# A change to a kernel

A Trainium2 kernel in Tile for eight cores. Each change is traced through the code before it is run; then its result is given, and at the end why.

## The inputs

From the reference program:

~~~python
D_MODEL = 1024
BATCH = 1
SEQ = 1024
DEPTH = 1
CTX_LEN = 256
GRID_W = 64
EPS = 1e-6
N_MOD = 6
MLA_HEADS = 8
Q_LORA = 256
KV_LORA = 128
QK_NOPE = 128
QK_ROPE = 64
V_DIM = 128
ROPE_THETA = 10000.0
ATTN_SCALE = (QK_NOPE + QK_ROPE) ** -0.5
Q_BLOCK = 128
D_INNER = 2 * D_MODEL
SSD_HEADDIM = 64
SSD_HEADS = D_INNER // SSD_HEADDIM
SSD_GROUPS = 4
HEADS_PER_GROUP = SSD_HEADS // SSD_GROUPS
D_STATE = 128
CONV_W = 5
CONV_DIM = D_INNER + 2 * SSD_GROUPS * D_STATE
CHUNK = 128
D_FF = -(-8 * D_MODEL // (3 * 256)) * 256
IN_SIZES = (Q_LORA, KV_LORA, QK_ROPE, D_INNER, CONV_DIM, 2 * SSD_HEADS, 2 * D_MODEL)
D_IN_PROJ = sum(IN_SIZES)
kernel_name = "hybrid_mla_ssd_dit_layer"
_first_inputs = setup_float32
_narrow_inputs = setup_float32
~~~

The reference program's inputs, by name, type and shape, before any split over the cores:

~~~text
x: bfloat16 [1, 1024, 1024]
c: bfloat16 [1, 1024]
ctx: bfloat16 [1, 256, 1024]
c_ctx: bfloat16 [1024]
w_ada: bfloat16 [1, 1024, 6144]
b_ada: bfloat16 [1, 6144]
w_norm_mix: bfloat16 [1, 1024]
w_in: bfloat16 [1, 1024, 7680]
w_q_norm: bfloat16 [1, 256]
w_uq: bfloat16 [1, 256, 1536]
w_kv_norm: bfloat16 [1, 128]
w_ukv: bfloat16 [1, 128, 2048]
conv_w: bfloat16 [1, 5, 3072]
conv_b: bfloat16 [1, 3072]
dt_bias: bfloat16 [1, 2, 32]
a_log: bfloat16 [1, 2, 32]
d_skip: bfloat16 [1, 32]
w_ssd_norm: bfloat16 [1, 2048]
w_o_mla: bfloat16 [1, 1024, 1024]
w_o_ssd: bfloat16 [1, 2048, 1024]
w_out: bfloat16 [1, 1024, 1024]
w_norm_ffn: bfloat16 [1, 1024]
w_ffn_in: bfloat16 [1, 1024, 5632]
w_ffn_down: bfloat16 [1, 2816, 1024]
w_norm_final: bfloat16 [1024]
~~~

## The kernel

This version passes the check below. Parts that the changes do not touch are left out, as marked.

~~~python
from contextlib import ExitStack
import numpy as np
import concourse.bass as bass
from concourse import mybir
F16 = mybir.dt.float16
BF = mybir.dt.bfloat16
F32 = mybir.dt.float32
AF = mybir.ActivationFunctionType
ALU = mybir.AluOpType
EPS = 1e-6
ASC = float(192 ** -0.5)
P = 128
# ... lines 13 to 20 stand in the diff
def _tables():
    t = np.arange(1024)
    freqs = 10000.0 ** (-np.arange(16) / 16.0)
# ... lines 24 to 31 left out
    sel = np.zeros((64, 8, 8), np.float32)
# ... lines 33 to 37 left out
    tri = np.zeros((128, 5, 128), np.float32)
# ... lines 39 to 44 left out
def kernel(tc, ins, outs):
# ... lines 46 to 50 left out
    sel_d = nc.inline_tensor(sel_np.astype(np.float16), name="selt")
    tri_d = nc.inline_tensor(tri_np.astype(np.float16), name="trih")
    tri_f = nc.inline_tensor(tri_np[:, 0:3].copy(), name="trif")
    x, ctx = ins["x"][0], ins["ctx"][0]
    w_in = ins["w_in"][0].rearrange("(k p) c -> p k c", p=P)
    pid = nc.partition_id()
    V, S, G, T = nc.vector, nc.scalar, nc.gpsimd, nc.tensor
    chain = []
    def load(dst, src, depth=3):
        i = nc.sync.dma_start(out=dst, in_=src)
        if len(chain) >= depth:
            tc.add_manual_dep(i.ins, chain[-depth].ins.name,
                              mybir.DependencyInfo(mybir.DependencyClass.Sync, mybir.DependencyReason.DATA),
                              reason="throttle")
        chain.append(i)
# ... lines 66 to 71 stand in the diff
            return pp.tile([P, 512], F32, name="mm", bufs=3)
        def tp(dt=F16):
            return pp.tile([P, 1024], dt, name="tp", bufs=2)
# ... lines 75 to 90 stand in the diff
        load(prm[55:60], cw[:, bass.ds(pid // 2 + 16, 1)])
# ... lines 92 to 167 stand in the diff
        pa = pool.tile([P, 8, 128], F16, name="pa")
# ... lines 169 to 175 stand in the diff
            pt = tp(BF)
            T.transpose(pt[:, 0:67], prm[:], identb[0:67, 0:67])
            pr = pool.tile([P, 67], F32, name="pr")
# ... lines 179 to 201 stand in the diff
                r = pool.tile([P, 16], F32, name="rstd", bufs=4)
                V.tensor_scalar(r[:np_, 0:n], ss, 1.0 / dim, EPS, ALU.mult, ALU.add)
                G.tensor_tensor(out=r[:np_, 0:n], in0=r[:np_, 0:n], in1=nhalf[:np_, 0:n], op=ALU.pow)
                return r
            def sumsq(src, acc, eng, np_=P, w=1024):
                j = pool.tile([P, 1024], BF, name="junk_" + eng, bufs=1)
                if eng == "S":
                    S.activation(j[:np_, 0:w], src, AF.Square, accum_out=acc)
                else:
                    V.scalar_tensor_tensor(out=j[:np_, 0:w], in0=src, scalar=1.0, in1=src, op0=ALU.mult,
                                           op1=ALU.mult, accum_out=acc)
# ... lines 213 to 221 left out
            hTo = pool.tile([P, 8, 160], F16, name="hTo")
            for q in range(2):
                pt = tp()
                for k in range(4):
                    kk = 4 * q + k
                    T.transpose(pt[:, k * 160:k * 160 + 128], xno[:, kk * 128:(kk + 1) * 128], ident)
                    T.transpose(pt[:, k * 160 + 128:(k + 1) * 160], xnc[:, kk * 128:(kk + 1) * 128], tri[0:32, 0, 0:32])
                for k in range(4):
                    kk = 4 * q + k
                    V.tensor_scalar(hTo[:, kk, 0:128], pt[:, k * 160:k * 160 + 128], s1[:, 0, kk:kk + 1],
# ... lines 232 to 237 stand in the diff
            pc = mm()
            for k in range(8):
                T.matmul(pc[0:32, 256:512], lhsT=hTo[:, k, 128:160], rhs=wm[:, k, 256:512], start=(k == 0), stop=(k == 7))
            lo = A.tile([P, 512], F32, name="lo")
            V.tensor_copy(lo[:], po[:])
            lc = A.tile([32, 512], F32, name="lc")
            S.copy(lc[:, 256:512], pc[0:32, 256:512])
# ... lines 245 to 265 left out
            V.tensor_tensor(out=ln[:, 416:448], in0=rt[:, 1], in1=rt[:, 2], op=ALU.add)
            pt = tp()
            for j in range(4):
                T.transpose(pt[:, j * 128:(j + 1) * 128], ln[:, j * 128:(j + 1) * 128], ident)
            for j in range(2):
                T.transpose(pt[:, 512 + j * 32:544 + j * 32], lnc[:, 256 + j * 128:384 + j * 128], tri[0:32, 0, 0:32])
            V.tensor_scalar(ag_s[:, 0:128], pt[:, 0:128], pr[:, 38:39], None, ALU.mult)
            V.tensor_scalar(ag_s[:, 128:256], pt[:, 128:256], pr[:, 39:40], None, ALU.mult)
            S.activation(ag_s[:, 256:384], pt[:, 256:384], AF.Copy, scale=pr[:, 40:41])
# ... lines 275 to 310 stand in the diff
                    col = 45 + 2 * k + tl if tl < 2 else (55 + k if tl == 2 else 60 + k)
                    G.tensor_scalar(cdiag[:, tl * 5 + k], ident, pr[:, col:col + 1], 1.0, ALU.mult, ALU.mult)
            uT = A.tile([P, 4, 1288], F16, name="uT", tag="wu")
            V.memset(uT[:, :, 0:2], 0.0)
            V.memset(uT[:, :, 1026:1030], 0.0)
            V.memset(uT[:, :, 1286:1288], 0.0)
# ... lines 317 to 337 stand in the diff
                    if tl == 3 and t0 == 1024:
                        continue
                    ps = mm()
                    for k in range(5):
                        T.matmul(ps[:, 0:n], lhsT=cdiag[:, tl * 5 + k], rhs=uT[:, tl, t0 + off - 2 + k:t0 + off - 2 + k + n],
                                 start=(k == 0), stop=(k == 4))
                    S.activation(xc[:, tl, t0:t0 + n], ps[:, 0:n], AF.Silu, bias=pr[:, 41 + tl:42 + tl])
                for j in range(t0 // 128, (t0 + n) // 128):
                    pt = tp()
# ... lines 347 to 366 stand in the diff
            V.tensor_copy(agc[:, 0].rearrange("p (r t) -> p r t", r=8), ag[:, :, 384:416])
            V.tensor_copy(agc[:, 1].rearrange("p (r t) -> p r t", r=8), ag[:, :, 544:576])
            dps = mm()
            for j in range(10):
                lhs = ag[64:128, j, 416:544] if j < 8 else agc[64:128, 1, (j - 8) * 128:(j - 7) * 128]
                T.matmul(dps[:, j * 8:(j + 1) * 8], lhsT=lhs, rhs=sel[64:128, :], start=True, stop=True)
            dt = pool.tile([P, 10, 8], F32, name="dt")
            V.tensor_tensor(out=dt[:], in0=dps[:, 0:80].rearrange("p (a b) -> p a b", b=8),
                            in1=dtb[:].unsqueeze(1).to_broadcast([P, 10, 8]), op=ALU.add)
# ... lines 376 to 394 left out
            dof = pool.tile([P, 2, 10, 4], F32, name="dof")
            dst_ = pool.tile([P, 2, 10, 4], F32, name="dstt")
# ... lines 397 to 399 left out
            S.activation(dst_[:].rearrange("p d c h -> p (d c h)"), tot[:], AF.Exp)
            for d in range(2):
                V.tensor_tensor(out=dst_[:, d], in0=dst_[:, d], in1=dt[:, :, 4 * d:4 * d + 4], op=ALU.mult)
            adh = pool.tile([P, 2, 10, 4], F16, name="adh")
            V.tensor_copy(adh[:], ad[:])
            def xs_b(j):
                return xtk[:, j, 0:256].rearrange("p (h q) -> p h q", h=4)
# ... lines 407 to 415 stand in the diff
            H = B2.tile([P, 9, 2, 256], BF, name="H")
            ords = [[8, 9, 0, 1, 2, 3, 4, 5, 6], [9, 8, 7, 6, 5, 4, 3, 2, 1]]
            for d in range(2):
                V.tensor_copy(H[:, 0, d], st[:, ords[d][0], d])
# ... lines 420 to 436 stand in the diff
                n = 512 if i < 2 else 256
                T.matmul(ps[:, 0:n], lhsT=wukv[:, 0:128], rhs=rhs, start=True, stop=True)
                V.tensor_copy(kT[:, i * 512:i * 512 + n], ps[:, 0:n])
            for i in range(3):
                ps = mm()
                js = range(4 * i, min(4 * i + 4, 10))
                for a, j in enumerate(js):
                    lhs = ag[:, j, 256:384] if j < 8 else agc[:, 0, (j - 8) * 128:(j - 7) * 128]
# ... lines 445 to 449 left out
            for i in range(2):
                rq = [ag[:, 4 * i:4 * i + 4, 0:128], ag[:, 4 * i:4 * i + 4, 128:256]]
                ps = mm()
                for k in range(2):
                    T.matmul(ps[:], lhsT=wuq[:, k, 0:128], rhs=rq[k], start=(k == 0), stop=(k == 1))
                S.copy(qT[:, i * 512:(i + 1) * 512], ps[:])
                pa1 = mm()
                for k in range(2):
                    T.matmul(pa1[0:64], lhsT=wuq[:, k, 128:192], rhs=rq[k], start=(k == 0), stop=(k == 1))
                pa2 = mm()
                for k in range(2):
                    T.matmul(pa2[0:64], lhsT=wsw[:, k], rhs=rq[k], start=(k == 0), stop=(k == 1))
                sl = slice(i * 512, (i + 1) * 512)
                t1 = B2.tile([64, 512], F32, name="rq1", bufs=1)
# ... lines 464 to 470 stand in the diff
                    n = 512 if i < 2 else 256
                    T.matmul(sp[:, i * 512:i * 512 + n], lhsT=qT[:, qt * 128:(qt + 1) * 128],
                             rhs=kT[:, i * 512:i * 512 + n], start=True, stop=False)
                    T.matmul(sp[:, i * 512:i * 512 + n], lhsT=qrT[:, qt * 128:(qt + 1) * 128],
                             rhs=krT[:, i * 512:i * 512 + n], start=False, stop=True)
                mx = B2.tile([P, 4], F32, name="mx", bufs=2)
                V.reduce_max(out=mx[:, 0:1], in_=sp[:, 0:1280], axis=mybir.AxisListType.X)
                V.tensor_scalar(mx[:, 1:2], mx[:, 0:1], -ASC, None, ALU.mult)
                pe = B2.tile([P, 1280], F16, name="pe", bufs=2)
                S.activation(pe[:], sp[:, 0:1280], AF.Exp, bias=mx[:, 1:2], scale=ASC, accum_out=mx[:, 2:3])
                V.reciprocal(mx[:, 3:4], mx[:, 2:3])
                peT = B2.tile([P, 10, P], F16, name="peT", bufs=2)
                for a, b in ((0, 8), (8, 10)):
# ... lines 484 to 490 stand in the diff
                yq = B2.tile([P, P], F16, name="yq", bufs=2)
                V.tensor_scalar(yq[:], ps[:, 0:128], mx[:, 3:4], None, ALU.mult)
                pt = tp()
                T.transpose(pt[:, 0:128], yq[:], ident)
                V.tensor_copy(pa_s[:, qt], pt[:, 0:128])
            sq = pool.tile([P, 8], F32, name="sq")
            def ssd(j):
                gp = mm()
                T.matmul(gp[:, 0:128], lhsT=xc[:, 2, j * 128:(j + 1) * 128], rhs=xc[:, 3, j * 128:(j + 1) * 128],
                         start=True, stop=True)
# ... lines 501 to 512 stand in the diff
                    for h in range(4):
                        T.matmul(dp[:, h * 128:(h + 1) * 128], lhsT=lw[:, h], rhs=tri[:, 1 + d], start=True, stop=True)
                    e = B2.tile([P, 4, P], BF, name="e", bufs=2)
                    S.activation(e[:].rearrange("p a b -> p (a b)"), dp[:], AF.Exp)
                    m = B2.tile([P, 4, P], BF, name="m", bufs=4)
                    V.tensor_tensor(out=m[:], in0=e[:], in1=gm[:, d].unsqueeze(1).to_broadcast([P, 4, P]), op=ALU.mult)
                    mt.append(m)
                yo = mm()
# ... lines 521 to 546 stand in the diff
                for i in range(2):
                    T.transpose(pt[:, i * 128:(i + 1) * 128], yb[:, i * 128:(i + 1) * 128], identb[:])
# ... lines 549 to 577 stand in the diff
        mix = C.tile([P, 1024], F16, name="mix")
        for hf in range(2):
            c0 = hf * 512
            ps = mm()
            for k in range(8):
                T.matmul(ps[:], lhsT=pa[:, k], rhs=wom_c[k // 4][:, k % 4, c0:c0 + 512], start=(k == 0), stop=(k == 7))
            tm = C.tile([P, 512], F32, name="tm", bufs=2)
            V.tensor_tensor(out=tm[:], in0=ps[:], in1=gt[:, c0:c0 + 512], op=ALU.mult)
            ps = mm()
            for k in range(16):
                T.matmul(ps[:], lhsT=pb[:, k // 2, (k % 2) * 128:(k % 2 + 1) * 128],
                         rhs=wos_c[k // 4][:, k % 4, c0:c0 + 512], start=(k == 0), stop=(k == 15))
            ts_ = C.tile([P, 512], F32, name="ts_", bufs=2)
# ... lines 591 to 605 stand in the diff
            T.transpose(pt[:, k * 128:(k + 1) * 128], mix[:, k * 128:(k + 1) * 128], ident)
        V.tensor_copy(mixT[:].rearrange("p a b -> p (a b)"), pt[:])
        x1 = C.tile([P, 1024], F32, name="x1")
        ss3 = C.tile([P, 4], F32, name="ss3")
        for hf in range(2):
            c0 = hf * 512
            ps = mm()
# ... lines 613 to 615 left out
            V.tensor_tensor(out=x1[:, c0:c0 + 512], in0=x1[:, c0:c0 + 512], in1=xo[:, c0:c0 + 512], op=ALU.add)
            sumsq(x1[:, c0:c0 + 512], ss3[:, hf:hf + 1], "S", w=512)
        V.tensor_tensor(out=ss3[:, 2:3], in0=ss3[:, 0:1], in1=ss3[:, 1:2], op=ALU.add)
        r3 = rstd_of(ss3[:, 2:3], 1, 1024)
        xn2 = C.tile([P, 1024], F16, name="xn2")
        V.tensor_scalar(xn2[:], x1[:], r3[:, 0:1], None, ALU.mult)
        h2T = C.tile([P, 8, P], F16, name="h2T")
        pt = tp()
# ... lines 624 to 630 stand in the diff
        def down(aT, k0, n):
            for i in range(n):
                k = k0 + i
                for hf in range(2):
                    T.matmul(yp[:, hf * 512:(hf + 1) * 512], lhsT=aT[:, i],
                             rhs=wfd_c[k // 4][:, k % 4, hf * 512:(hf + 1) * 512], start=(k == 0), stop=(k == 21))
        for j in range(6):
            n = 512 if j < 5 else 256
            gp, up = mm(), mm()
            for k in range(8):
                T.matmul(gp[:, 0:n], lhsT=h2T[:, k], rhs=wfi_c[j][0][:, k], start=(k == 0), stop=(k == 7))
            for k in range(8):
                T.matmul(up[:, 0:n], lhsT=h2T[:, k], rhs=wfi_c[j][1][:, k], start=(k == 0), stop=(k == 7))
            sg = C.tile([P, 512], F32, name="sg", bufs=2)
            S.activation(sg[:, 0:n], gp[:, 0:n], AF.Silu)
            ac = C.tile([P, 512], BF, name="ac", bufs=2)
            V.tensor_tensor(out=ac[:, 0:n], in0=sg[:, 0:n], in1=up[:, 0:n], op=ALU.mult)
            pt = tp(BF)
            m = n // 128
            for i in range(m):
                T.transpose(pt[:, i * 128:(i + 1) * 128], ac[:, i * 128:(i + 1) * 128], identb[:])
            aT = C.tile([P, 4, P], BF, name="aT", bufs=3)
            V.tensor_copy(aT[:, 0:m].rearrange("p a b -> p (a b)"), pt[:, 0:n])
            pend.append((aT, 4 * j, m))
            if len(pend) > 1:
# ... lines 656 to 662 stand in the diff
            c0 = hf * 512
            V.tensor_tensor(out=x2[:, c0:c0 + 512], in0=yp[:, c0:c0 + 512], in1=grow[1][:, c0:c0 + 512], op=ALU.mult)
            V.tensor_tensor(out=x2[:, c0:c0 + 512], in0=x2[:, c0:c0 + 512], in1=x1[:, c0:c0 + 512], op=ALU.add)
            sumsq(x2[:, c0:c0 + 512], ss4[:, hf:hf + 1], "S", w=512)
# ... lines 667 to 673 stand in the diff
~~~

## The check

Each version is built for the chip and then run in the instruction-level simulator with its race detector on. The run must end, and the outputs must be finite and agree with the reference within bounds. A version can fail by a data race, a semaphore race, a deadlock, NaN or inf, wrong values, a read of memory that it has not written, or a refusal by the build. The simulator fills memory that was never written with NaN and refuses most reads of bytes that still belong to an earlier tile. Tile gives a tile its slot at its first write; tiles of one tag take their slots in the order in which the code first writes them, while other ready work may be reordered; a deadlock over slots is found when the kernel is built.

## Change 1, to the kernel above

~~~diff
--- before.py
+++ after.py
@@ -13,8 +13,6 @@
 def input_shard_spec():
     ax = ("core_a", "core_b", "hbm")
     return {
-        "w_ada": (None, None, ax),
-        "b_ada": (None, ax),
         "w_uq": (None, None, ax),
         "w_ukv": (None, None, ax),
     }
@@ -66,6 +64,7 @@
         return i
     with tc.sbuf_pool(name="sb", bufs=1) as pool, tc.psum_pool(name="ps", bufs=1) as pp, ExitStack() as es:
         B = es.enter_context(tc.sbuf_pool(name="sbB", bufs=1))
+        W = es.enter_context(tc.sbuf_pool(name="sbW", bufs=1))
         esA = ExitStack()
         A = esA.enter_context(tc.sbuf_pool(name="sbA", bufs=1))
         def mm():
@@ -75,16 +74,23 @@
         prm = A.tile([67, P], BF, name="prm")
         def row(v):
             return v.rearrange("(a p) -> a p", p=P)
+        tri = pool.tile([P, 5, P], F16, name="tri")
+        G.dma_start(out=tri[:], in_=tri_d[:])
         S.dma_start(out=prm[0:8], in_=row(ins["c"][0]))
         S.dma_start(out=prm[8:16], in_=row(ins["c_ctx"]))
         S.dma_start(out=prm[16:24], in_=row(ins["w_norm_mix"][0]))
         S.dma_start(out=prm[24:32], in_=row(ins["w_norm_ffn"][0]))
-        S.dma_start(out=prm[32:38], in_=row(ins["b_ada"][0]))
         S.dma_start(out=prm[38:40], in_=row(ins["w_q_norm"][0]))
         S.dma_start(out=prm[40:41], in_=row(ins["w_kv_norm"][0]))
+        ba = row(ins["b_ada"][0])
+        wa_d = ins["w_ada"][0].rearrange("(k p) c -> p k c", p=P)
+        wada1 = A.tile([P, 8, 256], BF, name="wada1")
+        load(wada1[:, 0:4], wa_d[:, 0:4, bass.ds(pid * 256, 256)])
+        load(prm[32:34], ba[bass.ds(pid * 2, 2)])
+        load(prm[34:38], ba[bass.ds(pid * 4 + 16, 4)])
         cb = row(ins["conv_b"][0])
         cw = ins["conv_w"][0].rearrange("k (a p) -> k a p", p=P)
-        xb = load(prm[41:43], cb[bass.ds(pid * 2, 2)])
+        load(prm[41:43], cb[bass.ds(pid * 2, 2)])
         load(prm[43:44], cb[bass.ds(pid // 2 + 16, 1)])
         load(prm[44:45], cb[bass.ds(pid // 2 + 20, 1)])
         load(prm[45:55], cw[:, bass.ds(pid * 2, 2)])
@@ -92,76 +98,46 @@
         load(prm[60:65], cw[:, bass.ds(pid // 2 + 20, 1)])
         load(prm[65:67], row(ins["w_ssd_norm"][0])[bass.ds(pid * 2, 2)])
         chain.clear()
-        tri = pool.tile([P, 5, P], F16, name="tri")
-        G.dma_start(out=tri[:], in_=tri_d[:])
+        xo = pool.tile([P, 1024], BF, name="xo")
+        load(xo[:], x[bass.ds(pid * 128, 128), :])
+        load(wada1[:, 4:8], wa_d[:, 4:8, bass.ds(pid * 256, 256)])
+        xco = pool.tile([32, 1024], BF, name="xco")
+        load(xco[:], ctx[bass.ds(pid * 32, 32), :])
+        ident = tri[:, 0]
         trif = pool.tile([P, 3, P], F32, name="trif")
         G.dma_start(out=trif[:], in_=tri_f[:])
-        ident = tri[:, 0]
         identb = pool.tile([P, P], BF, name="identb")
         V.tensor_copy(identb[:], ident)
-        xo = pool.tile([P, 1024], BF, name="xo")
-        load(xo[:], x[bass.ds(pid * 128, 128), :])
-        xco = pool.tile([32, 1024], BF, name="xco")
-        load(xco[:], ctx[bass.ds(pid * 32, 32), :])
-        wada = A.tile([P, 8, 768], BF, name="wada", tag="wu")
-        wa_d = ins["w_ada"][0].rearrange("(k p) c -> p k c", p=P)
-        for k in range(0, 8, 2):
-            load(wada[:, k:k + 2], wa_d[:, k:k + 2])
-        xt = []
-        for j in range(10):
-            t = A.tile([P, 1024], BF, name="xt", bufs=5)
-            src = x[j * 128:(j + 1) * 128, :] if j < 8 else ctx[(j - 8) * 128:(j - 7) * 128, :]
-            if j < 8:
-                load(t[:], src)
-            else:
-                load(t[:], src)
-            xt.append(t)
-            if j == 3:
-                wm = A.tile([P, 8, 512], BF, name="wm", tag="g8", bufs=3)
-                load(wm[:, 0:4, 0:448], w_in[:, 0:4, 0:448])
-                load(wm[:, 4:8, 0:448], w_in[:, 4:8, 0:448])
-                load(wm[:, :, 448:512], w_in[:, :, 5568:5632])
-        sel = pool.tile([P, 8], F16, name="sel")
-        load(sel[64:128, :], sel_d[:, bass.ds(pid, 1), :])
         ropo = A.tile([P, 64], F32, name="ropo")
         load(ropo[:], rope_tok_d[bass.ds(pid * 128, 128), :])
+        wm = A.tile([P, 8, 512], BF, name="wm")
+        load(wm[:, 0:4, 0:448], w_in[:, 0:4, 0:448])
+        load(wm[:, 4:8, 0:448], w_in[:, 4:8, 0:448])
+        load(wm[:, :, 448:512], w_in[:, :, 5568:5632])
         wxb = A.tile([P, 8, 512], BF, name="wxb")
         load(wxb[:, :, 0:256], w_in[:, :, bass.ds(pid * 256 + 2496, 256)])
         load(wxb[:, :, 256:384], w_in[:, :, bass.ds((pid // 2) * 128 + 4544, 128)])
         load(wxb[:, :, 384:512], w_in[:, :, bass.ds((pid // 2) * 128 + 5056, 128)])
-        wz = A.tile([P, 8, 256], BF, name="wz")
-        load(wz[:], w_in[:, :, bass.ds(pid * 256 + 448, 256)])
-        wuq = pool.tile([P, 2, 192], BF, name="wuq")
-        load(wuq[:], ins["w_uq"][0].rearrange("(k p) c -> p k c", p=P))
-        wukv = pool.tile([P, 256], BF, name="wukv")
-        load(wukv[:], ins["w_ukv"][0])
-        dtb = pool.tile([P, 8], BF, name="dtb")
-        load(dtb[:].rearrange("p (d h) -> p d h", d=2),
-             ins["dt_bias"][0][:, bass.ds(pid * 4, 4)].partition_broadcast(P))
-        alog = pool.tile([P, 8], BF, name="alog")
-        load(alog[:].rearrange("p (d h) -> p d h", d=2),
-             ins["a_log"][0][:, bass.ds(pid * 4, 4)].partition_broadcast(P))
-        dsk = pool.tile([P, 4], BF, name="dsk")
-        load(dsk[:], ins["d_skip"][0][bass.ds(pid * 4, 4)].partition_broadcast(P))
         wom = ins["w_o_mla"][0].rearrange("(k p) c -> p k c", p=P)
         wos = ins["w_o_ssd"][0].rearrange("(k p) c -> p k c", p=P)
         wo = ins["w_out"][0].rearrange("(k p) c -> p k c", p=P)
         wfi = ins["w_ffn_in"][0].rearrange("(k p) c -> p k c", p=P)
         wfd = ins["w_ffn_down"][0].rearrange("(k p) c -> p k c", p=P)
-        def ring(a, b):
-            t = W.tile([P, 4096], BF, name="ring", bufs=7)
+        def ring(pl, n, a, b):
+            t = pl.tile([P, 4096], BF, name="ring" + str(n), bufs=n)
             return t[:, 0:a * b].rearrange("p (a b) -> p a b", a=a)
-        def ring_load(src, a, b):
-            t = ring(a, b)
+        def ring_load(pl, n, src, a, b):
+            t = ring(pl, n, a, b)
             load(t, src, depth=2)
             return t
-        wg_c = []
-        for j in range(4):
-            t = A.tile([P, 8, 512], BF, name="wg", tag="g8", bufs=3)
-            load(t[:], w_in[:, :, 5632 + j * 512:5632 + (j + 1) * 512], depth=2)
-            wg_c.append(t)
-        mod_s = pool.tile([P, 12], F32, name="mod_s")
-        mod_a = pool.tile([P, 8, 12], F32, name="mod_a")
+        def rows4(w, j, pl, n):
+            m = min(4, w.shape[1] - 4 * j)
+            return ring_load(pl, n, w[:, 4 * j:4 * j + m], m, 1024)
+        mod1s = pool.tile([P, 4], F32, name="mod1s")
+        mod1a = pool.tile([P, 8, 4], F32, name="mod1a")
+        mod2s = pool.tile([P, 8], F32, name="mod2s")
+        mod2a = pool.tile([P, 8, 8], F32, name="mod2a")
+        hTg = [A.tile([P, 8, 4, 160], F16, name="hTg%d" % i) for i in range(2)]
         ag_s = pool.tile([P, 576], F16, name="ag_s")
         ag = pool.tile([P, 8, 576], F16, name="ag")
         pa_s = pool.tile([P, 8, 128], F16, name="pa_s")
@@ -169,7 +145,7 @@
         pb_s = pool.tile([P, 8, 258], BF, name="pb_s")
         pb = pool.tile([P, 8, 258], BF, name="pb")
         with tc.collective(replica_groups=[list(range(8))],
-                           shared_outs=[mod_a[:], ag[:], pa[:], pb[:]], sems=4) as cc:
+                           shared_outs=[mod1a[:], mod2a[:], hTg[0][:], hTg[1][:], ag[:], pa[:], pb[:]], sems=7) as cc:
             def bcast(i, dst, src, **kw):
                 inc = cc.remote_dma_broadcast_einops(dst, src, remote_sem=cc.sems[i], **kw)
                 cc.wait_inc(cc.sems[i], inc, acquire=[dst])
@@ -179,23 +155,22 @@
             V.tensor_copy(pr[:], pt[:, 0:67])
             csil = A.tile([P, 8, 2], F16, name="csil")
             S.activation(csil[:].rearrange("p k i -> p i k"), pr[:, 0:16].rearrange("p (i k) -> p i k", i=2), AF.Silu)
-            mp = mm()
-            for j in range(6):
-                for k in range(8):
-                    T.matmul(mp[:, 2 * j:2 * j + 2], lhsT=wada[:, k, j * 128:(j + 1) * 128], rhs=csil[:, k],
-                             start=(k == 0), stop=(k == 7))
-            V.tensor_tensor(out=mod_s[:].rearrange("p (j i) -> p j i", i=2),
-                            in0=mp[:, 0:12].rearrange("p (j i) -> p j i", i=2),
-                            in1=pr[:, 32:38].unsqueeze(2).to_broadcast([P, 6, 2]), op=ALU.add)
-            bcast(0, mod_a[:], mod_s[:], repeat="R p f -> S p R f")
-            mod = mod_a[:].rearrange("p r (j i) -> p (r j) i", i=2)
+            def ada(w, n, b0, dst):
+                mp = mm()
+                for j in range(n):
+                    for k in range(8):
+                        T.matmul(mp[:, 2 * j:2 * j + 2], lhsT=w[:, k, j * 128:(j + 1) * 128], rhs=csil[:, k],
+                                 start=(k == 0), stop=(k == 7))
+                V.tensor_tensor(out=dst[:].rearrange("p (j i) -> p j i", i=2),
+                                in0=mp[:, 0:2 * n].rearrange("p (j i) -> p j i", i=2),
+                                in1=pr[:, b0:b0 + n].unsqueeze(2).to_broadcast([P, n, 2]), op=ALU.add)
+            ada(wada1, 2, 32, mod1s)
+            bcast(0, mod1a[:], mod1s[:], repeat="R p f -> S p R f")
+            mod = mod1a[:].rearrange("p r (j i) -> p (r j) i", i=2)
             s1 = pool.tile([P, 2, 8], F32, name="s1")
             for i in range(2):
                 V.scalar_tensor_tensor(out=s1[:, i], in0=mod[:, 8:16, i], scalar=1.0, in1=pr[:, 16:24],
                                        op0=ALU.add, op1=ALU.mult)
-            s2 = pool.tile([P, 8], F32, name="s2")
-            V.scalar_tensor_tensor(out=s2[:], in0=mod[:, 32:40, 0], scalar=1.0, in1=pr[:, 24:32],
-                                   op0=ALU.add, op1=ALU.mult)
             nhalf = pool.tile([P, 16], F32, name="nhalf")
             V.memset(nhalf[:], -0.5)
             def rstd_of(ss, n, dim, np_=P):
@@ -232,6 +207,9 @@
                                     mod[:, kk, 0:1], ALU.mult, ALU.add)
                     S.activation(hTo[:, kk, 128:160], pt[:, k * 160 + 128:(k + 1) * 160], AF.Identity,
                                  bias=mod[:, kk, 1:2], scale=s1[:, 1, kk:kk + 1])
+                bcast(1 + q, hTg[q][:], hTo[:, 4 * q:4 * q + 4], repeat="R p k f -> S p R k f")
+            wz = A.tile([P, 8, 256], BF, name="wz")
+            load(wz[:], w_in[:, :, bass.ds(pid * 256 + 448, 256)])
             po = mm()
             for k in range(8):
                 T.matmul(po[:], lhsT=hTo[:, k, 0:128], rhs=wm[:, k], start=(k == 0), stop=(k == 7))
@@ -275,36 +253,7 @@
             V.tensor_scalar(ag_s[:, 384:416], pt[:, 512:544], pr[:, 40:41], None, ALU.mult)
             S.copy(ag_s[:, 416:544], pt[:, 384:512])
             V.tensor_copy(ag_s[:, 544:576], pt[:, 544:576])
-            bcast(1, ag[:], ag_s[:], repeat="R p f -> S p R f")
-            hT = A.tile([P, 8, 1280], F16, name="hT")
-            for half in range(3):
-                js = [range(0, 4), range(4, 8), range(8, 10)][half]
-                n = len(js)
-                ssh = A.tile([P, 4], F32, name="ssh", bufs=3)
-                for i, j in enumerate(js):
-                    sumsq(xt[j][:], ssh[:, i:i + 1], "S" if j % 2 else "V")
-                rh = rstd_of(ssh[:, 0:n], n, 1024)
-                xn = []
-                for i, j in enumerate(js):
-                    t = A.tile([P, 1024], F16, name="xn", bufs=5)
-                    V.tensor_scalar(t[:], xt[j][:], rh[:, i:i + 1], None, ALU.mult)
-                    xn.append(t)
-                c = 1 if half == 2 else 0
-                for kk in range(0, 8, 2):
-                    pt = tp()
-                    for k in range(2):
-                        for i in range(n):
-                            T.transpose(pt[:, k * 512 + i * 128:k * 512 + (i + 1) * 128],
-                                        xn[i][:, (kk + k) * 128:(kk + k + 1) * 128], ident)
-                    for k in range(2):
-                        dst = hT[:, kk + k, half * 512:half * 512 + n * 128]
-                        src = pt[:, k * 512:k * 512 + n * 128]
-                        if k == 0:
-                            V.tensor_scalar(dst, src, s1[:, c, kk + k:kk + k + 1], mod[:, kk + k, c:c + 1],
-                                            ALU.mult, ALU.add)
-                        else:
-                            S.activation(dst, src, AF.Identity, bias=mod[:, kk + k, c:c + 1],
-                                         scale=s1[:, c, kk + k:kk + k + 1])
+            bcast(3, ag[:], ag_s[:], repeat="R p f -> S p R f")
             cdiag = A.tile([P, 20, P], F16, name="cdiag")
             for tl in range(4):
                 for k in range(5):
@@ -317,21 +266,20 @@
             zs = B.tile([P, 8, 256], F16, name="zs")
             xc = B.tile([P, 4, 1280], F16, name="xc")
             segs = [(0, 512, 2), (512, 512, 2), (1024, 256, 6)]
-            for (t0, n, off) in segs:
+            def rhs_h(k, si):
+                t = hTg[k // 4]
+                return t[:, 4 * si:4 * si + 4, k % 4, 0:128] if si < 2 else t[:, :, k % 4, 128:160]
+            first = None
+            for si, (t0, n, off) in enumerate(segs):
                 for tl in range(4):
-                    if tl == 3 and t0 == 1024:
+                    if tl == 3 and si == 2:
                         continue
                     ps = mm()
                     for k in range(8):
-                        T.matmul(ps[:, 0:n], lhsT=wxb[:, k, tl * 128:(tl + 1) * 128], rhs=hT[:, k, t0:t0 + n],
-                                 start=(k == 0), stop=(k == 7))
+                        i = T.matmul(ps[:, 0:n], lhsT=wxb[:, k, tl * 128:(tl + 1) * 128], rhs=rhs_h(k, si),
+                                     start=(k == 0), stop=(k == 7))
+                    first = first or i
                     (V.tensor_copy if tl % 2 else S.copy)(uT[:, tl, t0 + off:t0 + off + n], ps[:, 0:n])
-                for j in range(t0 // 128, min(8, (t0 + n) // 128)):
-                    ps = mm()
-                    for k in range(8):
-                        T.matmul(ps[:, 0:256], lhsT=hT[:, k, j * 128:(j + 1) * 128], rhs=wz[:, k],
-                                 start=(k == 0), stop=(k == 7))
-                    S.activation(zs[:, j], ps[:, 0:256], AF.Silu)
             xtk = B.tile([P, 10, 384], F16, name="xtk")
             for (t0, n, off) in segs:
                 for tl in range(4):
@@ -347,20 +295,45 @@
                     for tl in range(3):
                         T.transpose(pt[:, tl * 128:(tl + 1) * 128], xc[:, tl, j * 128:(j + 1) * 128], ident)
                     V.tensor_copy(xtk[:, j], pt[:, 0:384])
-            gt = pool.tile([P, 2048], F16, name="gt")
-            for j in range(4):
+            for j in range(8):
                 ps = mm()
                 for k in range(8):
-                    T.matmul(ps[:], lhsT=hTo[:, k, 0:128], rhs=wg_c[j][:, k], start=(k == 0), stop=(k == 7))
-                S.activation(gt[:, j * 512:(j + 1) * 512], ps[:], AF.Tanh, scale=0.5)
-            V.tensor_scalar(gt[:], gt[:], 0.5, 0.5, ALU.mult, ALU.add)
+                    T.matmul(ps[:, 0:256], lhsT=hTg[k // 4][:, j, k % 4, 0:128], rhs=wz[:, k],
+                             start=(k == 0), stop=(k == 7))
+                S.activation(zs[:, j], ps[:, 0:256], AF.Silu)
+            wuq = pool.tile([P, 2, 192], BF, name="wuq")
+            i = load(wuq[:], ins["w_uq"][0].rearrange("(k p) c -> p k c", p=P))
+            tc.add_manual_dep(i.ins, first.ins.name,
+                              mybir.DependencyInfo(mybir.DependencyClass.Sync, mybir.DependencyReason.DATA),
+                              reason="after the exchange")
+            sel = pool.tile([P, 8], F16, name="sel")
+            load(sel[64:128, :], sel_d[:, bass.ds(pid, 1), :])
+            dtb = pool.tile([P, 8], BF, name="dtb")
+            load(dtb[:].rearrange("p (d h) -> p d h", d=2),
+                 ins["dt_bias"][0][:, bass.ds(pid * 4, 4)].partition_broadcast(P))
+            alog = pool.tile([P, 8], BF, name="alog")
+            load(alog[:].rearrange("p (d h) -> p d h", d=2),
+                 ins["a_log"][0][:, bass.ds(pid * 4, 4)].partition_broadcast(P))
+            dsk = pool.tile([P, 4], BF, name="dsk")
+            load(dsk[:], ins["d_skip"][0][bass.ds(pid * 4, 4)].partition_broadcast(P))
+            wukv = pool.tile([P, 256], BF, name="wukv")
+            load(wukv[:], ins["w_ukv"][0])
+            wada2 = A.tile([P, 8, 512], BF, name="wada2")
+            load(wada2[:], wa_d[:, :, bass.ds(pid * 512 + 2048, 512)])
+            wg_c = [ring_load(W, 7, w_in[:, :, 5632 + j * 512:5632 + (j + 1) * 512], 8, 512) for j in range(4)]
+            wom_c = [rows4(wom, j, W, 7) for j in range(2)]
+            wos_c = [rows4(wos, 0, W, 7)]
+            ada(wada2, 4, 34, mod2s)
+            bcast(4, mod2a[:], mod2s[:], repeat="R p f -> S p R f")
+            mod2 = mod2a[:].rearrange("p r (j i) -> p (r j) i", i=2)
+            s2 = pool.tile([P, 8], F32, name="s2")
+            V.scalar_tensor_tensor(out=s2[:], in0=mod2[:, 16:24, 0], scalar=1.0, in1=pr[:, 24:32],
+                                   op0=ALU.add, op1=ALU.mult)
             esA.close()
-            W = es.enter_context(tc.sbuf_pool(name="sbW", bufs=1, reuse_waits="tile"))
+            D = es.enter_context(tc.sbuf_pool(name="sbD", bufs=1, reuse_waits="tile"))
             esB = ExitStack()
             B2 = esB.enter_context(tc.sbuf_pool(name="sbB2", bufs=1, reuse_waits="tile"))
-            wom_c = [ring_load(wom[:, 4 * j:4 * j + 4], 4, 1024) for j in range(2)]
-            wos_c = [ring_load(wos[:, 4 * j:4 * j + 4], 4, 1024) for j in range(4)]
-            wo_c = [ring_load(wo[:, 4 * j:4 * j + 4], 4, 1024) for j in range(2)]
+            wos_c += [rows4(wos, j, D, 2) for j in (1, 2)]
             ropt = B2.tile([64, 2, 1024], F16, name="ropt")
             G.dma_start(out=ropt[:], in_=rope_t_d[:])
             agc = pool.tile([P, 2, 256], F16, name="agc")
@@ -407,9 +380,8 @@
             st = B2.tile([P, 10, 2, 256], BF, name="st")
             for j in range(10):
                 xdd = B2.tile([P, 2, 4, 64], BF, name="xdd", bufs=2)
-                for d in range(2):
-                    V.tensor_tensor(out=xdd[:, d], in0=xs_b(j),
-                                    in1=dst_[:, d, j].unsqueeze(2).to_broadcast([P, 4, 64]), op=ALU.mult)
+                V.tensor_tensor(out=xdd[:], in0=xs_b(j).unsqueeze(1).to_broadcast([P, 2, 4, 64]),
+                                in1=dst_[:, :, j].unsqueeze(3).to_broadcast([P, 2, 4, 64]), op=ALU.mult)
                 ps = mm()
                 T.matmul(ps[:], lhsT=xtk[:, j, 256:384], rhs=xdd[:].rearrange("p d h q -> p (d h q)"), start=True, stop=True)
                 S.copy(st[:, j].rearrange("p d f -> p (d f)"), ps[:])
@@ -420,17 +392,20 @@
             for i in range(1, 9):
                 for d in range(2):
                     c = ords[d][i]
-                    G.tensor_tensor(out=H[:, i, d].rearrange("p (h q) -> p h q", h=4),
+                    E_ = G if d else V
+                    E_.tensor_tensor(out=H[:, i, d].rearrange("p (h q) -> p h q", h=4),
                                     in0=H[:, i - 1, d].rearrange("p (h q) -> p h q", h=4),
                                     in1=dec[:, d, c].unsqueeze(2).to_broadcast([P, 4, 64]), op=ALU.mult)
-                    G.tensor_tensor(out=H[:, i, d], in0=H[:, i, d], in1=st[:, c, d], op=ALU.add)
+                    E_.tensor_tensor(out=H[:, i, d], in0=H[:, i, d], in1=st[:, c, d], op=ALU.add)
             kT = B.tile([P, 1280], F16, name="kT")
-            krT = B.tile([64, 1280], F16, name="krT")
+            krT = B.tile([P, 1280], F16, name="krT")
             vv = B.tile([P, 10, P], F16, name="vv")
             qT = B.tile([P, 1024], F16, name="qT")
-            qrT = B.tile([64, 1024], F16, name="qrT")
-            G.tensor_copy(krT[:, 0:1024].rearrange("p (r t) -> p r t", r=8), ag[0:64, :, 416:544])
-            G.tensor_copy(krT[:, 1024:1280], agc[0:64, 1])
+            qrT = B.tile([P, 1024], F16, name="qrT")
+            V.memset(krT[64:128], 0.0)
+            V.memset(qrT[64:128], 0.0)
+            G.tensor_copy(krT[0:64, 0:1024].rearrange("p (r t) -> p r t", r=8), ag[0:64, :, 416:544])
+            G.tensor_copy(krT[0:64, 1024:1280], agc[0:64, 1])
             for i in range(3):
                 ps = mm()
                 rhs = ag[:, 4 * i:4 * i + 4, 256:384] if i < 2 else agc[:, 0]
@@ -464,7 +439,7 @@
                 t2 = B2.tile([64, 512], F32, name="rq2", bufs=1)
                 V.tensor_tensor(out=t1[:], in0=pa1[0:64], in1=ropt[:, 0, sl], op=ALU.mult)
                 V.tensor_tensor(out=t2[:], in0=pa2[0:64], in1=ropt[:, 1, sl], op=ALU.mult)
-                V.tensor_tensor(out=qrT[:, sl], in0=t1[:], in1=t2[:], op=ALU.add)
+                V.tensor_tensor(out=qrT[0:64, sl], in0=t1[:], in1=t2[:], op=ALU.add)
             def attn(qt):
                 sp = pp.tile([P, 1536], F32, name="s", bufs=1)
                 for i in range(3):
@@ -484,7 +459,7 @@
                     pt = tp()
                     for j in range(a, b):
                         T.transpose(pt[:, (j - a) * 128:(j - a + 1) * 128], pe[:, j * 128:(j + 1) * 128], ident)
-                    V.tensor_copy(peT[:, a:b].rearrange("p a b -> p (a b)"), pt[:, 0:128 * (b - a)])
+                    (V.tensor_copy if a else S.copy)(peT[:, a:b].rearrange("p a b -> p (a b)"), pt[:, 0:128 * (b - a)])
                 ps = mm()
                 for j in range(10):
                     T.matmul(ps[:, 0:128], lhsT=peT[:, j], rhs=vv[:, j], start=(j == 0), stop=(j == 9))
@@ -501,12 +476,15 @@
                 gm = B2.tile([P, 2, P], BF, name="gm", bufs=2)
                 V.tensor_tensor(out=gm[:], in0=gp[:, 0:128].unsqueeze(1).to_broadcast([P, 2, P]), in1=tri[:, 1:3],
                                 op=ALU.mult)
+                xd = B2.tile([P, 2, 4, 64], BF, name="xd", bufs=2)
+                G.tensor_tensor(out=xd[:], in0=xs_b(j).unsqueeze(1).to_broadcast([P, 2, 4, 64]),
+                                in1=dt[:, j].rearrange("p (d h) -> p d h", d=2).unsqueeze(3).to_broadcast([P, 2, 4, 64]),
+                                op=ALU.mult)
+                xD = B2.tile([P, 4, 64], BF, name="xD", bufs=2)
+                G.tensor_tensor(out=xD[:], in0=xs_b(j), in1=dsk[:].unsqueeze(2).to_broadcast([P, 4, 64]), op=ALU.mult)
                 mt = []
-                xd = B2.tile([P, 2, 4, 64], BF, name="xd", bufs=2)
                 for d in range(2):
-                    G.tensor_tensor(out=xd[:, d], in0=xs_b(j),
-                                    in1=dt[:, j, 4 * d:4 * d + 4].unsqueeze(2).to_broadcast([P, 4, 64]), op=ALU.mult)
-                    lw = B2.tile([P, 4, P], F16, name="lw", bufs=2)
+                    lw = B2.tile([P, 4, P], F16, name="lw", bufs=4)
                     G.tensor_tensor(out=lw[:], in0=tri[:, 3 + d].unsqueeze(1).to_broadcast([P, 4, P]),
                                     in1=adh[:, d, j].unsqueeze(2).to_broadcast([P, 4, P]), op=ALU.mult)
                     dp = mm()
@@ -521,26 +499,21 @@
                 cT = xc[:, 3, j * 128:(j + 1) * 128]
                 T.matmul(yo[:, 0:256], lhsT=cT, rhs=H[:, j + 1, 0], start=True, stop=True)
                 T.matmul(yo[:, 256:512], lhsT=cT, rhs=H[:, 8 - j, 1], start=True, stop=True)
+                t1 = B2.tile([P, 2, 4, 64], BF, name="t1", bufs=2)
+                V.tensor_tensor(out=t1[:], in0=yo[:].rearrange("p (d h q) -> p d h q", d=2, h=4),
+                                in1=dof[:, :, j].unsqueeze(3).to_broadcast([P, 2, 4, 64]), op=ALU.mult)
                 yd = mm()
-                for h in range(4):
-                    for d in range(2):
+                T.matmul(yd[:, 0:256], lhsT=identb[:], rhs=xD[:].rearrange("p a b -> p (a b)"), start=True, stop=False)
+                for d in range(2):
+                    T.matmul(yd[:, 0:256], lhsT=identb[:], rhs=t1[:, d].rearrange("p a b -> p (a b)"), start=False, stop=False)
+                for d in range(2):
+                    for h in range(4):
                         T.matmul(yd[:, h * 64:(h + 1) * 64], lhsT=mt[d][:, h], rhs=xd[:, d, h],
-                                 start=(d == 0), stop=(d == 1))
-                t1 = B2.tile([P, 2, 4, 64], F32, name="t1", bufs=2)
-                for d in range(2):
-                    V.tensor_tensor(out=t1[:, d], in0=yo[:, d * 256:(d + 1) * 256].rearrange("p (h q) -> p h q", h=4),
-                                    in1=dof[:, d, j].unsqueeze(2).to_broadcast([P, 4, 64]), op=ALU.mult)
-                xD = B2.tile([P, 4, 64], F32, name="xD", bufs=2)
-                G.tensor_tensor(out=xD[:], in0=xs_b(j), in1=dsk[:].unsqueeze(2).to_broadcast([P, 4, 64]), op=ALU.mult)
-                G.tensor_tensor(out=t1[:, 0], in0=t1[:, 0], in1=t1[:, 1], op=ALU.add)
-                G.tensor_tensor(out=xD[:], in0=xD[:], in1=t1[:, 0], op=ALU.add)
-                y = B2.tile([P, 256], F32, name="y", bufs=2)
-                V.tensor_tensor(out=y[:], in0=yd[:, 0:256], in1=xD[:].rearrange("p a b -> p (a b)"), op=ALU.add)
+                                 start=False, stop=(d == 1))
                 yb = B2.tile([P, 256], BF, name="yb", bufs=2)
-                G.tensor_tensor(out=yb[:], in0=y[:], in1=zs[:, j], op=ALU.mult)
+                V.tensor_tensor(out=yb[:], in0=yd[:, 0:256], in1=zs[:, j], op=ALU.mult)
                 jk = B2.tile([P, 256], BF, name="jk", bufs=1)
-                V.scalar_tensor_tensor(out=jk[:], in0=yb[:], scalar=1.0, in1=yb[:], op0=ALU.mult, op1=ALU.mult,
-                                       accum_out=sq[:, j:j + 1])
+                S.activation(jk[:], yb[:], AF.Square, accum_out=sq[:, j:j + 1])
                 V.tensor_copy(pb_s[:, j, 256:257], sq[:, j:j + 1])
                 V.tensor_tensor(out=pb_s[:, j, 257:258], in0=sq[:, j:j + 1], in1=pb_s[:, j, 256:257], op=ALU.subtract)
                 pt = tp(BF)
@@ -549,29 +522,52 @@
                 for i in range(2):
                     V.tensor_scalar(pb_s[:, j, i * 128:(i + 1) * 128], pt[:, i * 128:(i + 1) * 128],
                                     pr[:, 65 + i:66 + i], None, ALU.mult)
-            for j in range(8):
+            for j, jj in enumerate((3, 4, 2, 5, 1, 6, 0, 7)):
                 attn(j)
-                ssd(j)
-            bcast(2, pa[:], pa_s[:], rearrange="R p S f -> S p R f")
-            bcast(3, pb[:], pb_s[:], rearrange="R p S f -> S p R f")
+                ssd(jj)
+            bcast(5, pa[:], pa_s[:], rearrange="R p S f -> S p R f")
+            bcast(6, pb[:], pb_s[:], rearrange="R p S f -> S p R f")
+            gt = D.tile([P, 2048], F16, name="gt")
+            for j in range(4):
+                ps = mm()
+                for k in range(8):
+                    T.matmul(ps[:], lhsT=hTo[:, k, 0:128], rhs=wg_c[j][:, k], start=(k == 0), stop=(k == 7))
+                S.activation(gt[:, j * 512:(j + 1) * 512], ps[:], AF.Tanh, scale=0.5)
+            V.tensor_scalar(gt[:], gt[:], 0.5, 0.5, ALU.mult, ALU.add)
+            wos_c.append(rows4(wos, 3, W, 7))
+            wo_c = [rows4(wo, j, W, 7) for j in range(2)]
+            def fi_load(pl, n, c):
+                j, h = c // 2, c % 2
+                if j < 5:
+                    return ring_load(pl, n, wfi[:, :, 2816 * h + j * 512:2816 * h + (j + 1) * 512], 8, 512)
+                t = ring(pl, n, 8, 512)
+                load(t[:, :, 0:256], wfi[:, :, 2560:2816], depth=2)
+                load(t[:, :, 256:512], wfi[:, :, 5376:5632], depth=2)
+                return t
+            fi_c = [fi_load(W, 7, 0)]
             onesh = pool.tile([P, P], F16, name="onesh")
             V.memset(onesh[:], 1.0)
             grow = []
-            for s in (2, 5):
-                gr = pool.tile([P, 1024], F16, name="grow%d" % s)
+            for s in (0, 3):
+                gr = D.tile([P, 1024], F16, name="grow%d" % s)
                 for hh in range(2):
                     dg = B2.tile([P, 4, P], F16, name="dg", bufs=2)
                     G.tensor_tensor(out=dg[:], in0=ident.unsqueeze(1).to_broadcast([P, 4, P]),
-                                    in1=mod[:, 8 * s + 4 * hh:8 * s + 4 * hh + 4, 0].unsqueeze(2).to_broadcast([P, 4, P]),
+                                    in1=mod2[:, 8 * s + 4 * hh:8 * s + 4 * hh + 4, 0].unsqueeze(2).to_broadcast([P, 4, P]),
                                     op=ALU.mult)
                     ps = mm()
                     T.matmul(ps[:], lhsT=onesh[:], rhs=dg[:].rearrange("p a b -> p (a b)"), start=True, stop=True)
                     S.copy(gr[:, hh * 512:(hh + 1) * 512], ps[:])
                 grow.append(gr)
-            wnf = pool.tile([P, 1024], BF, name="wnf")
+            wnf = D.tile([P, 1024], BF, name="wnf")
             G.dma_start(out=wnf[:], in_=ins["w_norm_final"][:].partition_broadcast(P))
         esB.close()
         C = es.enter_context(tc.sbuf_pool(name="sbC", bufs=1, reuse_waits="tile"))
+        fi_c += [fi_load(C, 2, 1), fi_load(C, 2, 2)]
+        fi_c += [fi_load(pl, n, 3 + i) for i, (pl, n) in enumerate(((W, 7),) * 3 + ((D, 2),) * 2 + ((W, 7),) * 3)]
+        wfi_c = [(fi_c[2 * j], fi_c[2 * j + 1]) for j in range(5)]
+        wfi_c.append((fi_c[10][:, :, 0:256], fi_c[10][:, :, 256:512]))
+        wfd_c = [rows4(wfd, j, pl, n) for j, (pl, n) in enumerate(((W, 7), (C, 2), (C, 2), (W, 7), (W, 7), (W, 7)))]
         sst = C.tile([P, 1], F32, name="sst")
         V.reduce_sum(out=sst[:], in_=pb[:, :, 256:258], axis=mybir.AxisListType.XY)
         rs = rstd_of(sst[:], 1, 2048)
@@ -591,15 +587,6 @@
             V.scalar_tensor_tensor(out=ts_[:], in0=ps[:], scalar=rs[:, 0:1], in1=gt[:, 1024 + c0:1024 + c0 + 512],
                                    op0=ALU.mult, op1=ALU.mult)
             V.tensor_tensor(out=mix[:, c0:c0 + 512], in0=ts_[:], in1=tm[:], op=ALU.add)
-        wfi_c = []
-        for j in range(5):
-            wfi_c.append((ring_load(wfi[:, :, j * 512:(j + 1) * 512], 8, 512),
-                          ring_load(wfi[:, :, 2816 + j * 512:2816 + (j + 1) * 512], 8, 512)))
-        last = ring(8, 512)
-        load(last[:, :, 0:256], wfi[:, :, 2560:2816], depth=2)
-        load(last[:, :, 256:512], wfi[:, :, 5376:5632], depth=2)
-        wfi_c.append((last[:, :, 0:256], last[:, :, 256:512]))
-        wfd_c = [ring_load(wfd[:, 4 * j:min(22, 4 * j + 4)], min(4, 22 - 4 * j), 1024) for j in range(6)]
         mixT = C.tile([P, 8, P], F16, name="mixT")
         pt = tp()
         for k in range(8):
@@ -624,7 +611,7 @@
         for k in range(8):
             T.transpose(pt[:, k * 128:(k + 1) * 128], xn2[:, k * 128:(k + 1) * 128], ident)
         for k in range(8):
-            V.tensor_scalar(h2T[:, k], pt[:, k * 128:(k + 1) * 128], s2[:, k:k + 1], mod[:, 24 + k, 0:1],
+            V.tensor_scalar(h2T[:, k], pt[:, k * 128:(k + 1) * 128], s2[:, k:k + 1], mod2[:, 8 + k, 0:1],
                             ALU.mult, ALU.add)
         yp = pp.tile([P, 1536], F32, name="s", bufs=1)
         pend = []
@@ -656,7 +643,7 @@
                 down(*pend.pop(0))
         down(*pend.pop(0))
         fo_s = C.tile([P, 1024], BF, name="fo_s")
-        fo = C.tile([P, 8, 1024], BF, name="fo")
+        fo = [D.tile([P, 4096], BF, name="ring2", bufs=2) for i in range(2)]
         x2 = C.tile([P, 1024], F32, name="x2")
         ss4 = C.tile([P, 4], F32, name="ss4")
         for hf in range(2):
@@ -667,7 +654,12 @@
         V.tensor_tensor(out=ss4[:, 2:3], in0=ss4[:, 0:1], in1=ss4[:, 1:2], op=ALU.add)
         r4 = rstd_of(ss4[:, 2:3], 1, 1024)
         V.scalar_tensor_tensor(out=fo_s[:], in0=x2[:], scalar=r4[:, 0:1], in1=wnf[:], op0=ALU.mult, op1=ALU.mult)
-        with tc.collective(replica_groups=[list(range(8))], shared_outs=[fo[:]], sems=1) as cc2:
-            inc = cc2.remote_dma_broadcast_einops(fo[:], fo_s[:], remote_sem=cc2.sems[0], repeat="R p f -> S p R f")
-            cc2.wait_inc(cc2.sems[0], inc, acquire=[fo[:]])
-        nc.sync.dma_start(out=out[0].rearrange("(r p) d -> p r d", p=P), in_=fo[:])
+        with tc.collective(replica_groups=[list(range(8))], shared_outs=[fo[0][:], fo[1][:]], sems=2) as cc2:
+            for hf in range(2):
+                dst = fo[hf][:].rearrange("p (r f) -> p r f", r=8)
+                inc = cc2.remote_dma_broadcast_einops(dst, fo_s[:, hf * 512:(hf + 1) * 512], remote_sem=cc2.sems[hf],
+                                                      repeat="R p f -> S p R f")
+                cc2.wait_inc(cc2.sems[hf], inc, acquire=[fo[hf][:]])
+        for hf in range(2):
+            nc.sync.dma_start(out=out[0].rearrange("(r p) d -> p r d", p=P)[:, :, hf * 512:(hf + 1) * 512],
+                              in_=fo[hf][:].rearrange("p (r f) -> p r f", r=8))
~~~

### Trace

1. Hunks, in order.
- Spec: `w_ada` and `b_ada` become unsharded.
- Pool `W` opens before `A`.
- `tri` moves up. `wada1` takes 256 columns at `pid*256`, and `prm[32:38]` is filled in two loads.
- `wada`, `xt`, tag `g8` and the early small loads go. `wm` and `wxb` stay in `A`. `ring` now takes a pool and a count. `mod1*`, `mod2*` and `hTg` appear, with seven semaphores.
- `ada()` appears. `hTo` halves are broadcast into `hTg`, and `hT` is gone.
- Projections read `hTg`, and `zs` moves later. The `wuq` load gets a manual dependency on `first`. `wada2` and the ring loads follow.
- Pool `D` (tag `ring2`, 2 slots) opens, then `B2`. `xdd` merges, and `H` splits between G and V.
- `krT` and `qrT` widen to 128 partitions. SSD sums on PE, with `lw` at 4 slots.
- `gt`, `grow` and `wnf` move to `D`. FFN rings span `W`, `D` and `C`. `fo` becomes two `ring2` tiles.

2. Modulation indices. Does each core cover its columns? The first part gives `pid*256` up to 7·256+256 = 2048, bias rows `pid*2` up to 16. The second gives 2048+7·512+512 = 6144, bias rows 16+32 = 48. `mod1a` flattens to 16 groups, and scale is `mod[:, 8:16]`. `mod2` has 32: old 16, 24, 32 and 40 become 0, 8, 16 and 24. The code uses `s in (0, 3)`, `8 + k` and `16:24`. All agree, and `pr[:, 34:38]` matches `b0=34, n=4`.

3. Token exchange. `hTg[q]` is `[P, 8, 4, 160]` and the source is `hTo[:, 4*q:4*q+4]`. `rhs_h(k, 0)` reads ranks 0..3, 128 columns each, 512 in all. At si=2 it reads 8·32 = 256 columns, in rank order, which is the context order. Semaphores 1 and 2 are distinct from 0 and 3, and `acquire=[dst]` precedes the reads in `bcast`.

4. Can the manual dependency cycle? `load(wuq)` waits for the last matmul of the first `wxb` group. That matmul needs `wxb`, `hTg`, `wm`-independent data and `s1`, all loaded earlier on the sync queue, as is `wz`. Nothing before `first` reads `wuq`, `sel`, `dtb` or `wukv`. No cycle forms.

5. Ring slots of `W`, 7: wg0–3, wom0, wom1, wos0 fill it. Then wos3, wo0, wo1, fi0 take the four wg slots, freed by the `gt` matmuls, which read only `hTo` and wg. fi3–5 take wom0, wom1 and wos0 after the mix. fi8–10 take wos3, wo0, wo1. wfd0 takes fi0 (free after FFN j=0) and is first read by `down` at j=1. wfd3–5 take fi3–5, released at j=1 and j=2, while they are needed at j=4, j=5 and the final `down`. In `C`, wfd1 and wfd2 replace fi1 and fi2, freed at j=0 and j=1. In `D`, wos1, wos2, then fi6, fi7, then `fo`. The sync order matches these releases, so no load blocks one that its own release needs.

6. SSD accumulation. Does `yd` lose its start? The `xD` matmul starts 0:256, the `t1` matmuls add the same 256 columns, and the eight head matmuls add 64 columns each without start. The Trainium skill states that a matmul without the first flag adds where the bit is set; the first matmul set all 256 columns. The operands `identb`, `xD`, `t1`, `mt` and `xd` are BF. `yb` is V reading one PSUM operand, which is legal. G touches only SBUF in `xd` and `xD`.

7. Zero halves. `V.memset(krT[64:128], 0.0)` and the same for `qrT` cover the widened contraction; rows 0:64 are written by G for `krT` and V for `qrT`. Nothing unwritten enters the scores.

8. Space. `W` (7·8192 = 57344) used to open after `A`. Now `B`, `W`, `D` and `B2` are open together with `pool`. Does that still fit? Bytes per partition, small tiles rounded to 32:
- `pool`: tri 1280, xo 2048, xco 2048, trif 1536, identb 256, mod tiles 448, ag_s and ag 10368, pa_s and pa 4096, pb_s and pb 8256, pr 288, s1 and nhalf 128, rstd 256, junk_S 2048, hTo 2560, wuq 768, wukv 512, sel/dtb/alog/dsk/s2 160, agc 1024, dt/dof/dstt 960, adh 160, sq 32, onesh 256. Sum 39488, unseen tiles not counted.
- `B`: zs 4096, xc 10240, xtk 7680, kT, krT, vv 7680, qT and qrT 4096. Sum 33792.
- `D`: ring2 16384, gt 4096, grow 4096, wnf 2048. Sum 26624.
- `B2`: ropt 4096, st 10240, xdd 2048, H 9216, rq1 and rq2 4096, mx 64, pe 5120, peT 5120, yq 512, gm 1024, xd 2048, xD 1024, lw 4096, e 2048, m 4096, t1 2048, yb 1024, jk 512, dg 2048. Sum 60480.
Total with `W`: 39488+33792+57344+26624+60480 = 217728.

9. The limit. The Trainium skill's SBUF page gives 224 KiB active per partition and about 208 KiB after the descriptor scratch. 217728 is about 4,800 above, before unseen tiles such as `wsw`, `ad` and `tot`. Does the passing version contradict this count? There, `pool` had gt, grow and wnf as well, 49728; `B` 33792; `W` 57344; `B2` with lw 2048, t1 4096, xD 2048 and y 2048 is 63552. The sum is 204416, which fits under about 208 KiB. The change saves 3072 net in `B2` beyond what moved to `D`, and adds the 16384 of `ring2`: +13312.

10. Other phases. `A` is 73312 printed, giving 203936 with `pool`, `B` and `W`. `C` is 52320, giving 209568 with `D`. Both are under the limit as printed. Only the `B2` phase crosses it. Low-partition tiles such as `ropt` and `xco` still reserve their bytes on all partitions, so they give nothing back.

11. Final exchange. Each `fo[hf]` holds 8·512 = 4096 columns, with its own semaphore in `cc2`; the output halves are disjoint. The riskiest reuse, fi6 and fi7 slots as shared outputs, is after FFN j=3.

12. Weighing. Indices, slot orders and exchanges trace clean. The one fault is space: `D` plus `B2` on top of `W` exceeds the stated usable SBUF, which would be met at build, before any run; this holds only as far as the steps above trace. The margin is a few KiB and rests on the 16 KiB scratch being reserved in full; were it not, 224 KiB would hold the total. The forecast is a build refusal for lack of space, with moderate confidence.

Verdict before the run: the build refuses it (chance of passing: 42 in 100).

### Result

The version was refused by the build.

~~~text
ValueError: Not enough space for pool "sbA" with 78.09375 kb per partition, max_allocated=0 in MemoryType.SB. There was 76.71875 kb per partition left
Pool allocated at kernel.py:81
~~~

## Why change 1 failed

Another version passed the same check. Against the failing version (the hunks that bear on the fault; 6 others are left out):

~~~diff
--- before.py
+++ after.py
@@ -110,7 +110,7 @@
         V.tensor_copy(identb[:], ident)
         ropo = A.tile([P, 64], F32, name="ropo")
         load(ropo[:], rope_tok_d[bass.ds(pid * 128, 128), :])
-        wm = A.tile([P, 8, 512], BF, name="wm")
+        wm = A.tile([P, 8, 512], BF, name="wm", tag="wm", bufs=1)
         load(wm[:, 0:4, 0:448], w_in[:, 0:4, 0:448])
         load(wm[:, 4:8, 0:448], w_in[:, 4:8, 0:448])
         load(wm[:, :, 448:512], w_in[:, :, 5568:5632])
@@ -318,11 +318,10 @@
             load(dsk[:], ins["d_skip"][0][bass.ds(pid * 4, 4)].partition_broadcast(P))
             wukv = pool.tile([P, 256], BF, name="wukv")
             load(wukv[:], ins["w_ukv"][0])
-            wada2 = A.tile([P, 8, 512], BF, name="wada2")
+            wada2 = A.tile([P, 8, 512], BF, name="wada2", tag="wm", bufs=1)
             load(wada2[:], wa_d[:, :, bass.ds(pid * 512 + 2048, 512)])
-            wg_c = [ring_load(W, 7, w_in[:, :, 5632 + j * 512:5632 + (j + 1) * 512], 8, 512) for j in range(4)]
-            wom_c = [rows4(wom, j, W, 7) for j in range(2)]
-            wos_c = [rows4(wos, 0, W, 7)]
+            wg_c = [ring_load(W, 6, w_in[:, :, 5632 + j * 512:5632 + (j + 1) * 512], 8, 512) for j in range(4)]
+            wom_c = [rows4(wom, j, W, 6) for j in range(2)]
             ada(wada2, 4, 34, mod2s)
             bcast(4, mod2a[:], mod2s[:], repeat="R p f -> S p R f")
             mod2 = mod2a[:].rearrange("p r (j i) -> p (r j) i", i=2)
@@ -435,8 +434,8 @@
                 for k in range(2):
                     T.matmul(pa2[0:64], lhsT=wsw[:, k], rhs=rq[k], start=(k == 0), stop=(k == 1))
                 sl = slice(i * 512, (i + 1) * 512)
-                t1 = B2.tile([64, 512], F32, name="rq1", bufs=1)
-                t2 = B2.tile([64, 512], F32, name="rq2", bufs=1)
+                t1 = B2.tile([64, 512], F32, name="rq1", tag="pe", bufs=2)
+                t2 = B2.tile([64, 512], F32, name="rq2", tag="peT", bufs=2)
                 V.tensor_tensor(out=t1[:], in0=pa1[0:64], in1=ropt[:, 0, sl], op=ALU.mult)
                 V.tensor_tensor(out=t2[:], in0=pa2[0:64], in1=ropt[:, 1, sl], op=ALU.mult)
                 V.tensor_tensor(out=qrT[0:64, sl], in0=t1[:], in1=t2[:], op=ALU.add)
@@ -628,7 +626,7 @@
                 T.matmul(gp[:, 0:n], lhsT=h2T[:, k], rhs=wfi_c[j][0][:, k], start=(k == 0), stop=(k == 7))
             for k in range(8):
                 T.matmul(up[:, 0:n], lhsT=h2T[:, k], rhs=wfi_c[j][1][:, k], start=(k == 0), stop=(k == 7))
-            sg = C.tile([P, 512], F32, name="sg", bufs=2)
+            sg = C.tile([P, 512], F32, name="sg", tag="tm", bufs=2)
             S.activation(sg[:, 0:n], gp[:, 0:n], AF.Silu)
             ac = C.tile([P, 512], BF, name="ac", bufs=2)
             V.tensor_tensor(out=ac[:, 0:n], in0=sg[:, 0:n], in1=up[:, 0:n], op=ALU.mult)
~~~

`pool`, `B` and `W` stay open while `A` is placed, because the change opens `W` before `A`; previously it opened after `esA.close()`. So `ring7` in `W`, 7 × 8192 = 57344 bytes, now coexists with all of `A`.

`A` itself shrinks, from 99968 printed bytes to 73312, as `hT`, `xt`, `xn` and tag `g8` go, so the overlap with `W` is what breaks it. It still holds 20480 bytes for the two `hTg` tiles and a separate 8192 for `wada2`, beside `wm` of 8192. The message gives `sbA` 78.09375 KiB = 79968 bytes against 76.71875 KiB = 78560 left, so it is 1408 short. Printed `A` tiles come to 73312; the other 6656 are in left-out lines. The deciding rule is the message's: a pool must fit in what the open pools leave.

The repair puts `wada2` in the slot of `wm` (`tag="wm", bufs=1`), saving 8192 in `A`. `ring_load(W, 6, ...)` frees another 8192. Either alone covers 1408; this is a cure, since `wm` has been read before `wada2` is needed.

Later phases were over too (not run). Against 78560, printed `D` plus `B2` is 26624 + 60480 = 87104, and `D` plus `C` is 26624 + 52320 = 78944. With 86752 left, the printed lines of the repair give 83008 for `D` plus `B2` after `rq1` and `rq2` share `pe` and `peT`, and 74848 for `D` plus `C` after `sg` shares `tm`; the six left-out hunks are not counted.

On a chip. The build refuses this version, so no program exists and nothing reaches a chip.

The trace in hindsight. The forecast was right. The pool it blamed was not the one refused: step 12 says "The one fault is space: `D` plus `B2`", but `sbA` is met first, 1408 bytes short.

Step 8 decided it. Its sum recounts correctly, and the fault it names is real though later: 87104 against 78560. The passing version lacks it.

Step 10 is false in "Only the `B2` phase crosses it": `sbA` is 79968 against 78560, and `D` plus `C` at 78944 is 384 over. Its sums are right "as printed", but they rest on printed tiles alone, without the 6656 bytes of left-out lines in `A` or the left-out tiles of the pools already open. Step 12 repeats the error in "The one fault".

Step 4 is false in "all loaded earlier on the sync queue": V computes `s1`, and a broadcast delivers `hTg`. The result does not settle step 9's scratch size.

To carry over. When a change opens a pool earlier, so that it overlaps another pool's lifetime, total every set of pools open together. Where a phase's printed sum leaves only a few KiB and lines are left out, treat it as undecided rather than fitting.
